# A change to a kernel

A Trainium2 kernel in raw Bass. Each change is traced through the code before it is run; then its result is given, and at the end why.

## The inputs

From the reference program:

~~~python
D_MODEL = 1024
BATCH = 1
SEQ = 128
DEPTH = 2
DEC_BATCH = 1
DEC_SEQ = 512
PAST_LEN = 256
GRID_W = 64
MIX_WIDTH = D_MODEL
ATT_WIDTH = MIX_WIDTH // 2
CONV_WIDTH = MIX_WIDTH - ATT_WIDTH
N_ATT_HEADS = 4
V_HEAD_DIM = ATT_WIDTH // N_ATT_HEADS
QK_HEAD_DIM = V_HEAD_DIM // 2
N_CONV_GROUPS = 8
CONV_K = 3
ROPE_BASE = 10000.0
D_FF = 2816
N_EXPERTS = 8
TOP_K = 2
D_FF_EXPERT = 1408
N_DENSE = (DEPTH + 1) // 2
N_MOE = DEPTH // 2
N_MOD = 6
Q_BLOCK = 128
NORM_EPS = 1e-6
IN_COLS = 3 * ATT_WIDTH + 3 * CONV_WIDTH
kernel_name = 'hybrid_diffattn_shortconv_prefix_dit_step'
_drawn_inputs = setup_inputs
def setup_inputs(seed: int = 0) -> dict:
    key = jax.random.key(seed)
    ks = jax.random.split(key, 21)
    f32 = jnp.float32
    def nrm(k, shape, s):
        return jax.random.normal(k, shape, f32) * s
    return {
        'x_prompt': nrm(ks[0], (BATCH, SEQ, D_MODEL), 1.0),
        'x_sample': nrm(ks[1], (DEC_BATCH, DEC_SEQ, D_MODEL), 1.0),
        'cache_k': nrm(ks[2], (DEC_BATCH, DEPTH, PAST_LEN, N_ATT_HEADS, 2, QK_HEAD_DIM), 1.0),
        'cache_v': nrm(ks[3], (DEC_BATCH, DEPTH, PAST_LEN, N_ATT_HEADS, V_HEAD_DIM), 1.0),
        'c': nrm(ks[4], (DEC_BATCH, D_MODEL), 1.0),
        'c_ctx': nrm(ks[5], (D_MODEL,), 1.0),
        'w_ada': nrm(ks[6], (DEPTH, D_MODEL, N_MOD * D_MODEL), 0.5 * D_MODEL ** -0.5),
        'b_ada': nrm(ks[7], (DEPTH, N_MOD * D_MODEL), 0.01),
        'norm_mix_g': 1.0 + nrm(ks[8], (DEPTH, D_MODEL), 0.02),
        'norm_ffn_g': 1.0 + nrm(ks[9], (DEPTH, D_MODEL), 0.02),
        'w_in': nrm(ks[10], (DEPTH, D_MODEL, IN_COLS), D_MODEL ** -0.5),
        'lambda_qk': nrm(ks[11], (DEPTH, 4, QK_HEAD_DIM), 0.1),
        'subln_g': 1.0 + nrm(ks[12], (DEPTH, V_HEAD_DIM), 0.02),
        'conv_w': nrm(ks[13], (DEPTH, CONV_K, CONV_WIDTH), CONV_K ** -0.5),
        'w_out': nrm(ks[14], (DEPTH, MIX_WIDTH, D_MODEL), MIX_WIDTH ** -0.5),
        'w_gu_dense': nrm(ks[15], (N_DENSE, D_MODEL, 2 * D_FF), D_MODEL ** -0.5),
        'w_down_dense': nrm(ks[16], (N_DENSE, D_FF, D_MODEL), D_FF ** -0.5),
        'w_router': nrm(ks[17], (N_MOE, D_MODEL, N_EXPERTS), D_MODEL ** -0.5),
        'w_gu_moe': nrm(ks[18], (N_MOE, N_EXPERTS, D_MODEL, 2 * D_FF_EXPERT), D_MODEL ** -0.5),
        'w_down_moe': nrm(ks[19], (N_MOE, N_EXPERTS, D_FF_EXPERT, D_MODEL), D_FF_EXPERT ** -0.5),
        'final_g': 1.0 + nrm(ks[20], (D_MODEL,), 0.02),
    }
def setup_inputs(seed=0):
    import zlib
    import numpy as np
    out = dict(_drawn_inputs(seed))
    spreads = {}
    factors = {'norm_mix_g': 2.804,
     'norm_ffn_g': 3.576,
     'subln_g': 24.885,
     'final_g': 8.812,
     'cache_k': 8.0,
     'cache_v': 8.0}
    for name, (base, spread) in spreads.items():
        noise = np.random.default_rng([zlib.crc32(name.encode()), seed]).standard_normal(out[name].shape)
        drawn = base * np.exp(spread * noise) if base else spread * noise
        out[name] = __import__('jax').numpy.asarray(drawn.astype(out[name].dtype))
    for name, factor in factors.items():
        out[name] = (out[name] * factor).astype(out[name].dtype)
    return out
~~~

## The kernel

This version passes the check below. Parts that the changes do not touch are left out, as marked.

~~~python
from contextlib import ExitStack
import concourse.bass as bass
from concourse import mybir
P = 128
D = 1024
KB = D // P
CTX, LAT, PAST = 128, 512, 256
T = CTX + LAT
HALF = T // 2
TT = T // P
NKEY = LAT + PAST
KCOLS = T + PAST
KT = KCOLS // P
LAYERS = 2
HEADS, QK, VH = 4, 64, 128
CONV_BLOCKS = 4
EXPERTS = 8
CAP = 208
ROUNDS = -(-T // CAP)
ST = -(-CAP // P)
ROWS = [min(P, CAP - P * _i) for _i in range(ST)]
FF = 1408
FB = FF // P
EPS = 1e-6
CHUNK = 8 * P
RAW, SPLIT = 6, 3
ADA_CH, IN_CH, OUT_CH, UNIT_CH = 48, 24, 8, 33
LAM_INIT = [0.8 - 0.6 * 2.718281828459045 ** (-0.3 * l) for l in range(LAYERS)]
SWAP = [(i + 16) % 32 for i in range(32)]
F32 = mybir.dt.float32
F32R = mybir.dt.float32r
U32 = mybir.dt.uint32
I32 = mybir.dt.int32
ALU = mybir.AluOpType
ACT = mybir.ActivationFunctionType
AX = mybir.AxisListType.X
SEGMENTS = [(0, slice(0, CTX), slice(0, CTX), 0), (0, slice(CTX, HALF), slice(CTX, HALF), 1),
            (1, slice(0, HALF), slice(HALF, T), 1)]
TOKENS_OF = [(slice(0, CTX), 0), (slice(CTX, T), 1)]
def unit_groups():
    groups = []
    for c in range(2 * FB):
        groups.append((c, c, True, True, [(i, i) for i in range(KB)]))
    pieces = [(d, k) for d in range(KB) for k in range(FB)]
    for c in range(FB):
        part = [(i, *pieces[8 * c + i]) for i in range(8)]
        for d in sorted({p[1] for p in part}):
            mine = [(i, k) for i, dd, k in part if dd == d]
            groups.append((2 * FB + c, 2 * FB + d, mine[0][0] == 0, mine[-1][1] == FB - 1, mine))
    return groups
UNIT = unit_groups()
EXPERT = [("gather", i, i, None) for i in range(2)] + [("turn", i, 2 + i, None) for i in range(ST)] \
    + [("scatter", t, 4 + t, None) for t in range(TT)] + [("gu", c, 12 + c, c) for c in range(2 * FB)] \
    + [("down", k, 34, 2 * FB + k) for k in range(FB)]
EXPERT_BLOCKS = 36
EXPERT_OPERANDS = 2 + FB + ST
GENERAL = ROUNDS * EXPERTS
LAST_E = EXPERTS - 1
PRELOAD = RAW + 2
FAR = 65536.0
START = [("idx", 0, 0)] + [("xt", 0, t) for t in range(TT)]
def main_items():
    out = START + [("tr", 0, 0), ("tr", 0, 1)]
    for e in range(EXPERTS):
        for c in range(2 * FB):
            out.append(("gu", e, c))
            if e < LAST_E and c == 13:
                out.append(("idx", e + 1, 0))
            if e == LAST_E and c in (5, 6):
                out.append(("turn", e, c - 5))
        if e < LAST_E:
            out += [("tr", e + 1, 0), ("tr", e + 1, 1)]
        for k in range(FB):
            out.append(("down", e, k))
            if e == LAST_E and k % 2 == 0 and k // 2 < TT:
                out.append(("comb", e, k // 2))
    return out
def main_plan():
    rows, q, g, n = [], 0, 0, 0
    for kind, e, i in main_items():
        if kind == "comb":
            rows.append((kind, e, i, None, None, None))
            continue
        c = n if kind in ("gu", "down") else None
        rows.append((kind, e, i, q, g if kind != "down" else g - (2 if i else 0), c))
        q += 1
        g += (2 if i == 0 else 0) if kind == "down" else 1
        n += c is not None
    return rows, q, g, n
MAIN, MAIN_Q, MAIN_G, MAIN_N = main_plan()
MAIN_REST = MAIN[1:]
LAST_ORDER = [(0, 0), (1, 0), (0, 1), (1, 1), (2, 0), (2, 1), (3, 0), (3, 1), (4, 0), (4, 1)]
LO_BASE = [0]
for _e in range(EXPERTS):
    LO_BASE.append(LO_BASE[-1] + 2 + FB + (2 * ST if _e == LAST_E else 0))
ADA_FIRST = [("rows", 0, 0), ("rows", 0, 1), ("rows", 1, 0), ("turn", 0, 0), ("norm", 0, 0), ("rows", 1, 1),
             ("spread", 0, 0), ("turn", 1, 0)]
ADA_BLOCK = {("rows", 0): 0, ("rows", 1): 1, ("turn", 0): 2, ("turn", 1): 3, ("norm", 0): 4, ("spread", 0): 4}
QUAD = 4
def mingle(items, groups, allowed):
    ada = [("rows", g, q) for g in groups for q in range(2)]
    spots = [i for i in range(len(items)) if allowed(i)]
    at = {}
    for n, row in enumerate(ada):
        i = n * len(spots) // len(ada)
        at.setdefault(spots[i], []).append(("ada",) + row)
        if row[2] == 1:
            at.setdefault(spots[min(i + 1, len(spots) - 1)], []).append(("ada", "turn", row[1], 0))
    out = []
    for i, item in enumerate(items):
        out.append(item)
        out += at.get(i, [])
    return out
DENSE = mingle([("unit", u, i) for u in range(2) for i in range(len(UNIT))], range(5, 9),
               lambda i: i > 1 and i % len(UNIT) < 2 * FB)
IN_KINDS = [("k", j) for j in range(4)] + [("q", j) for j in range(4)] + [("v", j) for j in range(4)] \
    + [("gc", j) for j in range(4)] + [("xin", j) for j in range(4)] + [("gb", j) for j in range(4)]
IN_SEQ = {l: [] for l in range(LAYERS)}
for _c, (_kind, _j) in enumerate(IN_KINDS):
    for _l in range(LAYERS):
        IN_SEQ[_l].append((_kind, _j))
        if _kind == "gc":
            IN_SEQ[_l].append(("turn", _j))
IN_SEQ[0] = mingle(IN_SEQ[0], range(2, 5), lambda i: i > 0)
IN_SEQ[1] = mingle(IN_SEQ[1], range(9, 12), lambda i: i > 0)
def numbered(seq):
    out, c = [], 0
    for item in seq:
        has = item[0] == "unit" and UNIT[item[2]][2] or item[0] not in ("turn", "unit", "ada")
        out.append((item, c if has else None))
        c += has
    return out, c
def blocks_of(seq):
    at, count, out = {}, 0, []
    for item in seq:
        key = item if item[0] == "ada" else (item[1], UNIT[item[2]][1])
        if key not in at:
            at[key] = count
            count += 1
        out.append(at[key])
    return out, count
IN_ITEMS = {l: numbered(IN_SEQ[l]) for l in range(LAYERS)}
DENSE_ITEMS = numbered(DENSE)
DENSE_BLOCKS = blocks_of(DENSE)
PAD = {}
def plan():
    at, n, q, g = {}, 0, 0, 0
    for l in range(LAYERS):
        items, chunks = IN_ITEMS[l]
        steps = [("ada", 0, len(ADA_FIRST), 5)] if l == 0 else []
        steps += [("norm1", 0, 2 * l, l), ("in", chunks, len(items), len(items)),
                 ("sub", 0, HEADS, None), ("out", OUT_CH, OUT_CH, OUT_CH), ("norm2", 0, 2, 1)]
        if l % 2 == 0:
            steps += [("ffn", DENSE_ITEMS[1], len(DENSE), DENSE_BLOCKS[1])]
        else:
            steps += [("route", 0, 3 + TT, 3 + TT),
                      ("ffn", MAIN_N, MAIN_Q, MAIN_G)]
        for name, dn, dq, dg in steps:
            if dg is None:
                dg = (1 - g) % 4
                PAD[l] = dg
            at[l, name] = (n, q, g)
            n, q, g = n + dn, q + dq, g + dg
    return at
AT = plan()
NORM_AT = [(0, ADA_FIRST.index(("norm", 0, 0)), ADA_BLOCK["norm", 0]), AT[0, "norm2"], AT[1, "norm1"],
           AT[1, "norm2"]]
SPREAD_AT = [ADA_FIRST.index(("spread", 0, 0))] + [_at[1] + 1 for _at in NORM_AT[1:]]
ROWS_AT = [AT[0, "ada"][1] + ADA_FIRST.index(("rows", 0, 0))] + [
    AT[_l, _stage][1] + _i for _l, _stage, _seq in ((0, "in", IN_SEQ[0]), (0, "ffn", DENSE), (1, "in", IN_SEQ[1]))
    for _i, _item in enumerate(_seq) if _item[:2] == ("ada", "rows")]
ROWS_FIRST = [AT[0, "ada"][1] + ADA_FIRST.index(("rows", _g, _q)) for _g in range(2) for _q in range(2)]
STEPS = [(h, t, 0, CTX) if t == 0 else (h, t, CTX, NKEY) for h in range(HEADS) for t in range(TT)]
NS = len(STEPS)
def tails(i):
    return sum(nk > 512 for _, _, _, nk in STEPS[:i + 1])
TAILS = tails(NS - 1)
def hybrid_step(nc, xT, condT, ada_w, in_w, out_w, gu_w, down_w, router_w, b_ada, g_mix, g_ffn, g_fin, lam_qk,
                subln, conv_w, kcT, vc, cos, sin, ident, iota, below, moe_down_w, y, newk, newv):
    with ExitStack() as ctx:
        def sb(name, shape, dt=F32, c=ctx):
            return c.enter_context(nc.sbuf_tensor(name, shape, dt))
        def sem(name):
            return ctx.enter_context(nc.semaphore(name))
        x = sb("x", [P, KB, T])
        with ExitStack() as ops:
            a_hi = sb("a_hi", [P, KB, T], F32R, c=ops)
            a_lo = sb("a_lo", [P, KB, T], F32R, c=ops)
        yab = sb("yab", [P, 2, TT, D])
        ht = yab[:, 0]
        raw = sb("raw", [P, RAW, CHUNK])
        w_hi = sb("w_hi", [P, SPLIT, CHUNK], F32R)
        w_lo = sb("w_lo", [P, SPLIT, CHUNK], F32R)
        st = sb("st", [P, 2, T])
        tt = sb("tt", [P, 2, T])
        sq = sb("sq", [P, 2, T])
        ss = sb("ss", [P, T])
        diag = sb("diag", [P, TT, P])
        rms = sb("rms", [P, HEADS, TT])
        eps = sb("eps", [P, 1])
        cos_s = sb("cos_s", [P, LAT])
        sin_s = sb("sin_s", [P, LAT])
        ones = sb("ones", [P, P])
        idn = sb("idn", [P, P])
        cond = sb("cond", [P, KB, 2])
        cs = sb("cs", [P, KB, 32])
        fold = sb("fold", [P, 2])
        bada = sb("bada", [P, LAYERS, 6 * KB])
        mods = sb("mods", [P, LAYERS, 6 * KB, 2])
        gains = sb("gains", [P, LAYERS, 2, KB, 2])
        gmix = sb("gmix", [P, LAYERS, KB])
        gffn = sb("gffn", [P, LAYERS, KB])
        tsum = sb("tsum", [P, TT])
        trms = sb("trms", [P, TT])
        cond_f = sb("cond_f", [P, ST])
        cond_row = sb("cond_row", [P, ST], U32)
        lp = sb("lp", [P, 2 * QK])
        lsum = sb("lsum", [P, LAYERS, 2])
# ... lines 219 to 287 left out
            before = sb("before", [P, TT + 1, EXPERTS], c=moe)
# ... lines 289 to 302 left out
        ps = ctx.enter_context(nc.psum_tensor("ps", [P, 4, 2, 512], F32))
        S = ps[:, 0:3].rearrange("p a b c -> p a (b c)")
        PT = ps[:, 3].rearrange("p b c -> p (b c)")[:, 0:NKEY]
        OT = ps[:, 3, 1, NKEY - 512:512].rearrange("p (a b) -> p a b", a=2)
# ... lines 307 to 320 left out
        ada_full = sem("ada_full")
        pro_full = [sem(f"pro_full{i}") for i in range(3)]
        cs_ready = sem("cs_ready")
        mod_ready = sem("mod_ready")
        x_new = sem("x_new")
        sq_done = sem("sq_done")
        ss_add = sem("ss_add")
        root_done = sem("root_done")
        diag_ready = sem("diag_ready")
        att_sum = sem("att_sum")
        att_ms = sem("att_ms")
        xn_done = sem("xn_done")
        h_done = sem("h_done")
        ahi_done = sem("ahi_done")
        alo_done = sem("alo_done")
        kq_raw = sem("kq_raw")
        kq_ready = sem("kq_ready")
        vt_ready = sem("vt_ready")
        gcx_ready = sem("gcx_ready")
        conv_ready = sem("conv_ready")
        vtok_ready = sem("vtok_ready")
        row_done = sem("row_done")
        lam_sum = sem("lam_sum")
        lam_exp = sem("lam_exp")
        scores_done = sem("scores_done")
        max_done = sem("max_done")
        exp_done = sem("exp_done")
        comb_done = sem("comb_done")
        scores_even = sem("scores_even")
        tr_done = sem("tr_done")
        tr_tail = sem("tr_tail")
        pt_tail = sem("pt_tail")
        pt_ready = sem("pt_ready")
        pv_done = sem("pv_done")
        att_ready = sem("att_ready")
        att_sq = sem("att_sq")
        att_root = sem("att_root")
        att_norm = sem("att_norm")
        silu_done = sem("silu_done")
        gate_sum = sem("gate_sum")
        up_sum = sem("up_sum")
        gate_part = sem("gate_part")
        up_part = sem("up_part")
        t_done = sem("t_done")
        dv_ready = sem("dv_ready")
        ev_ready = sem("ev_ready")
        lgT_ready = sem("lgT_ready")
        mask_ready = sem("mask_ready")
        most_ready = sem("most_ready")
        gates_set = sem("gates_set")
        gates_hi = sem("gates_hi")
        gates_ready = sem("gates_ready")
        ht_done = sem("ht_done")
        ht_out = sem("ht_out")
        tok_set = sem("tok_set")
        tok_hi = sem("tok_hi")
        tok_ready = sem("tok_ready")
        slots_ready = sem("slots_ready")
        gx_in = sem("gx_in")
        ey_ready = sem("ey_ready")
        ey_free = sem("ey_free")
        yg_out = sem("yg_out")
        zeroed = sem("zeroed")
        places_ready = sem("places_ready")
        xt_done = sem("xt_done")
        xt_sum = sem("xt_sum")
        gate_set = sem("gate_set")
        gate_out = sem("gate_out")
        rows_in = sem("rows_in")
        cond_ready = sem("cond_ready")
        gate_of_in = sem("gate_of_in")
        ey_scaled = sem("ey_scaled")
        x_added = sem("x_added")
        row_scaled = sem("row_scaled")
        tsum_done = sem("tsum_done")
        trms_ready = sem("trms_ready")
        early_in = sem("early_in")
        late_rows = sem("late_rows")
        weighed = sem("weighed")
        comb_ready = sem("comb_ready")
        hst_in = [sem(f"hst_in{i}") for i in range(2)]
        hst_hi = sem("hst_hi")
        hst_lo = sem("hst_lo")
        rcol_set = sem("rcol_set")
        rank_moved = sem("rank_moved")
        sel_ready = sem("sel_ready")
        selT_ready = sem("selT_ready")
        gslot_ready = sem("gslot_ready")
        yblk = sem("yblk")
        out_done = sem("out_done")
        k_out = sem("k_out")
        v_out = sem("v_out")
        FC0 = 2 * FB
        h_rows = nc.dram_tensor("h_rows", (T, D), F32, kind="Internal").ap()
        gates_d = nc.dram_tensor("gates_d", (2, D), F32, kind="Internal").ap()
        y_rows = nc.dram_tensor("y_rows", (LAST_E * CAP, D), F32, kind="Internal").ap()
        block = ctx.enter_context(nc.Block())
        count = 0
        operand = {}
        for l in range(LAYERS):
            for what, k in (("h1", KB), ("cat", KB), ("h2", KB), ("act", 2 * FB if l % 2 == 0 else 0)):
                if l % 2 and what == "h2":
                    k = 0
                operand[l, what] = count
                count += k
        @block.sync
        def _(sp):
            def load(n, src, it=0, per=0):
                if n >= RAW:
                    sp.wait_ge(lo_done, n - RAW + 1 + per * it)
                sp.dma_start(raw[:, n % RAW, :], src).then_inc(raw_full[n % RAW], 16)
            def load_cache(l):
                sp.dma_start(kT[:, :, T:KCOLS], kcT[l]).then_inc(cache_in[l], 16)
                sp.dma_start(vtok[:, TT:KT, :], vc[l]).then_inc(cache_in[l], 16)
            def quad(l, grp, q):
                return ada_w[l, KB * grp + QUAD * q:KB * grp + QUAD * (q + 1)].rearrange("c p d -> p c d")
            def load_rows(u, l, grp, q):
                sp.wait_ge(mm_done, ROWS_AT[u - 1] + 1)
                sp.dma_start(ada_raw[:], quad(l, grp, q)).then_inc(ada_full, 16)
            sp.dma_start(cond[:], condT).then_inc(cond_in, 16)
            sp.dma_start(ada_raw[:], quad(0, 0, 0)).then_inc(ada_full, 16)
            for dst, src in ((bada, b_ada), (idn, ident), (gmix, g_mix)):
                sp.dma_start(dst[:], src).then_inc(consts_in, 16)
            for kb in range(KB):
                sp.dma_start(x[:, kb, :], xT[:, kb, :]).then_inc(x_in[kb], 16)
                if kb == KB // 2 - 1:
                    sp.dma_start(ada_pro[:, 0], quad(0, 0, 1)).then_inc(pro_full[0], 16)
            for q in range(2):
                sp.dma_start(ada_pro[:, 1 + q], quad(0, 1, q)).then_inc(pro_full[1 + q], 16)
            n, u = 0, 1
            late = [(gffn, g_ffn), (subg, subln), (convw, conv_w), (cos_s, cos), (sin_s, sin),
                    (wr, router_w), (iot, iota), (bel, below), (lq, lam_qk.partition_broadcast(P))]
            for l in range(LAYERS):
                w = 0
                for item, c in IN_ITEMS[l][0]:
                    if c == RAW:
                        if l == 0:
                            sp.wait_ge(mm_done, ROWS_FIRST[-1] + 1)
                            for dst, src in late:
                                sp.dma_start(dst[:], src).then_inc(late_in, 16)
                        else:
                            sp.wait_ge(pv_done, l * NS)
                            sp.wait_ge(mm_done, AT[l, "norm1"][1])
                        load_cache(l)
                    if item[:2] == ("ada", "rows"):
                        load_rows(u, item[2] // 6, item[2] % 6, item[3])
                        u += 1
                    elif c is not None:
                        load(n, in_w[l, w])
                        n, w = n + 1, w + 1
                for c in range(OUT_CH):
                    load(n, out_w[l, c])
                    n += 1
                sp.wait_ge(kq_raw, 8 * l + 4)
                sp.dma_start(newk[l], kT[:, :, 0:CTX]).then_inc(k_out, 16)
                sp.wait_ge(vt_ready, 4 * (l + 1))
                sp.dma_start(newv[l], vT[:, :, 0:CTX]).then_inc(v_out, 16)
                if l % 2 == 0:
                    sp.wait_ge(alo_done, operand[l, "cat"] + KB)
                    for item, c in DENSE_ITEMS[0]:
                        if item[:2] == ("ada", "rows"):
                            load_rows(u, item[2] // 6, item[2] % 6, item[3])
                            u += 1
                        elif c is not None:
                            half, cc = item[1], UNIT[item[2]][0]
                            load(n, gu_w[2 * FB * half + cc] if cc < 2 * FB else down_w[half, cc - 2 * FB])
                            n += 1
                else:
                    def load_rows_of_gates():
                        sp.wait_ge(mm_done, AT[l, "ffn"][1] + len(START))
                        sp.wait_ge(gate_out, 32)
                        for c in range(2):
                            sp.dma_start(gate_rows[:, c, :], gates_d[c].partition_broadcast(P)).then_inc(rows_in, 16)
                        sp.dma_start(gfin_row, g_fin.partition_broadcast(P)).then_inc(rows_in, 16)
                    def store_tokens():
                        for t in range(TT):
                            for hf in range(2):
                                cols = slice(512 * hf, 512 * (hf + 1))
                                sp.wait_ge(yblk, 2 * t + hf + 1)
                                sp.dma_start(y[t * P:(t + 1) * P, cols], x_tok[:, t, cols]).then_inc(out_done, 16)
                    def source(e, cc):
                        return gu_w[2 * FB * (2 + e) + cc] if cc < 2 * FB else moe_down_w[e, cc - 2 * FB]
                    def experts(first):
                        with sp.Fori(0, EXPERTS // 2) as it:
                            for c in range(PRELOAD, 2 * UNIT_CH + PRELOAD):
                                load(n + c, source(2 * it + c // UNIT_CH, c % UNIT_CH), first + it, 2 * UNIT_CH)
                    sp.wait_ge(gate_set, 1)
                    with nc.allow_non_contiguous_dma("one value per feature, once"):
                        for c in range(2):
                            sp.dma_start(gates_d[c].rearrange("(k p) -> p k", p=P), mods[:, l, 5 * KB:6 * KB, c])\
                                .then_inc(gate_out, 16)
                    for c in range(PRELOAD):
                        if c == RAW:
                            for t in range(TT):
                                sp.wait_ge(ht_done, t + 1)
                                sp.dma_start(h_rows[t * P:(t + 1) * P, :], ht[:, t, :]).then_inc(ht_out, 16)
                        load(n + c, source(0, c))
                    sp.wait_ge(most_ready, 1)
                    with sp.If(sp.value_load(most_i[0:1, 0:1], min_val=0, max_val=T) > CAP):
                        load_rows_of_gates()
                        for t in range(TT):
                            if t >= 2:
                                sp.wait_ge(hst_lo, t - 1)
                            sp.dma_start(hst[:, t % 2, :], h_rows[t * P:(t + 1) * P, :]).then_inc(hst_in[t % 2], 16)
                        with sp.Fori(0, ROUNDS) as r:
                            experts(EXPERTS // 2 * r)
                        store_tokens()
                    with sp.Else():
                        for c in range(PRELOAD, MAIN_N):
                            if c == 2 * UNIT_CH:
                                load_rows_of_gates()
                            load(n + c, source(c // UNIT_CH, c % UNIT_CH))
                        store_tokens()
            sp.wait_ge(out_done, 16 * 2 * TT)
            sp.wait_ge(k_out, 16 * LAYERS)
            sp.wait_ge(v_out, 16 * LAYERS)
        @block.tensor
        def _(pe):
            def open_block(g, it=0, per=0):
                if g >= 4:
                    pe.wait_ge(blk_free, g - 3 + per * it)
            def product(out, wsl, opnd_hi, opnd_lo, first, last):
                s, i = wsl
                whi = w_hi[:, s, i * P:(i + 1) * P]
                wlo = w_lo[:, s, i * P:(i + 1) * P]
                for w, o, f, e in ((whi, opnd_hi, first, False), (whi, opnd_lo, False, False),
                                   (wlo, opnd_hi, False, last)):
                    for hf in range(2):
                        ins = nc.tensor.matmul(out[:, hf, 0:HALF], w, o[:, hf * HALF:(hf + 1) * HALF],
                                               start=f, stop=e)
                return ins
            def project_out(l, opnd):
                n0, q0, g0 = AT[l, "out"]
                order = [4, 5, 6, 7, 0, 1, 2, 3]
                for c in range(2, OUT_CH):
                    pe.wait_ge(lo_done, n0 + c + 1)
                    open_block(g0 + c)
                    for j, k in enumerate(order):
                        ins = product(ps[:, (g0 + c) % 4], ((n0 + c) % SPLIT, k), a_hi[:, k, :], a_lo[:, k, :],
                                      j == 0, j == KB - 1)
                    ins.then_inc(mm_done, 1)
            def sums_of(g, col, parts):
                for t in range(TT):
                    for squares in parts:
                        ins = nc.tensor.matmul(ps[:, g % 4, 0, col + t:col + t + 1], squares[:, t * P:(t + 1) * P],
                                               ones[:, 0:1], start=squares is parts[0], stop=squares is parts[-1])
                ins.then_inc(mm_done, 1)
            def spread(g, d):
                for hf in range(2):
                    ins = nc.tensor.matmul(ps[:, g % 4, hf, 0:HALF], ones[:], d[:, hf * HALF:(hf + 1) * HALF],
                                           start=True, stop=True)
                ins.then_inc(mm_done, 1)
            def norm_sums(i):
                n0, q0, g0 = NORM_AT[i]
                open_block(g0)
                pe.wait_ge(ss_add, KB * (i + 1))
                sums_of(g0, 0, [ss[:], sq[:, (KB - 1) % 2, :]])
            def norm_spread(i):
                pe.wait_ge(diag_ready, i + 1)
                spread(NORM_AT[i][2], diag[:].rearrange("p t c -> p (t c)"))
            def weigh_conditions(src, g, q, first, last):
                for hf in range(2):
                    for j in range(QUAD):
                        ins = nc.tensor.matmul(ps[32 * j:32 * (j + 1), g % 4, hf, :], cs[:, QUAD * q + j, :],
                                               src[:, j, hf * 512:(hf + 1) * 512], start=first, stop=last)
                ins.then_inc(mm_done, 1)
            def turn_rows(g, count):
                pe.wait_ge(row_done, count)
                open_block(g)
                for j in range(KB):
                    ins = nc.tensor.matmul(ps[:, g % 4, 0, 2 * j:2 * j + 2], mrow[:, j * P:(j + 1) * P], fold[:],
                                           start=True, stop=True)
                ins.then_inc(mm_done, 1)
            def two_blocks(blocks, opnd, order, j0=0, j1=KB):
                if j0 == 0:
                    for n, g in blocks:
                        pe.wait_ge(lo_done, n + 1)
                        open_block(g)
                for j in range(j0, j1):
                    k = order[j]
                    pe.wait_ge(alo_done, opnd + j + 1)
                    for n, g in blocks:
                        ins = product(ps[:, g % 4], (n % SPLIT, k), a_hi[:, k, :], a_lo[:, k, :], j == 0, j == KB - 1)
                        if j == KB - 1:
                            ins.then_inc(mm_done, 1)
            pe.wait_ge(ones_set, 1)
            for l in range(LAYERS):
                if l == 0:
                    n0, q0, g0 = AT[l, "ada"]
                    pe.wait_ge(cs_ready, 1)
                    for kind, grp, q in ADA_FIRST:
                        g = g0 + ADA_BLOCK[kind, grp]
                        if (kind, grp, q) == ("rows", 0, 0):
                            pe.wait_ge(ada_full, 16)
                            weigh_conditions(ada_raw, g, q, True, False)
                        elif kind == "rows":
                            pe.wait_ge(pro_full[2 * grp + q - 1], 16)
                            weigh_conditions(ada_pro[:, 2 * grp + q - 1], g, q, q == 0, q == 1)
                        elif kind == "norm":
                            norm_sums(0)
                        elif kind == "spread":
                            norm_spread(0)
                        else:
                            pe.wait_ge(fold_ready, 1)
                            turn_rows(g, grp + 1)
                    u = 1
                else:
                    norm_sums(2 * l)
                    norm_spread(2 * l)
                n0, q0, g0 = AT[l, "in"]
                two_blocks([(n0, g0), (n0 + 1, g0 + 1)], operand[l, "h1"], list(range(KB)))
                for b, (item, c) in enumerate(IN_ITEMS[l][0]):
                    if b < 2:
                        continue
                    kind, j = item[0], item[1]
                    if kind == "ada":
                        if item[1] == "turn":
                            turn_rows(g0 + b, item[2] + 1)
                        else:
                            open_block(g0 + b)
                            pe.wait_ge(ada_full, 16 * (u + 1))
                            weigh_conditions(ada_raw, g0 + b, item[3], True, True)
                            u += 1
                        continue
                    if kind != "turn":
                        pe.wait_ge(lo_done, n0 + c + 1)
                    open_block(g0 + b)
                    if kind == "turn":
                        pe.wait_ge(vt_ready, 4 * l + j + 1)
                        for t in range(TT):
                            ins = nc.tensor.transpose(ps[:, (g0 + b) % 4, t // 4, (t % 4) * P:(t % 4 + 1) * P],
                                                      vT[:, j, t * P:(t + 1) * P], idn[:])
                    else:
                        for k in range(KB):
                            ins = product(ps[:, (g0 + b) % 4], ((n0 + c) % SPLIT, k), a_hi[:, k, :], a_lo[:, k, :],
                                          k == 0, k == KB - 1)
                    ins.then_inc(mm_done, 1)
                if l == 0:
                    pe.wait_ge(late_in, 16 * 9)
                pe.wait_ge(blk_free, g0 + len(IN_SEQ[l]))
                pe.wait_ge(kq_ready, 8 * (l + 1))
                pe.wait_ge(cache_in[l], 32)
                pe.wait_ge(vtok_ready, 4 * (l + 1))
                def scores(*ms):
                    todo = []
                    for m in ms:
                        if m >= 2 * NS:
                            continue
                        if m >= 3:
                            pe.wait_ge(exp_done, 2 * l * NS + m - 2)
                        nk = STEPS[m // 2][3]
                        todo += [(c0, m, min(nk, c0 + 512), min(nk, c0 + 512) == nk) for c0 in range(0, nk, 512)]
                    for c0, m, c1, last in sorted(todo):
                        h, t, k0, nk = STEPS[m // 2]
                        rows = slice(QK * (m % 2), QK * (m % 2 + 1))
                        ins = nc.tensor.matmul(S[:, m % 3, c0:c1], qT[rows, h, t * P:(t + 1) * P],
                                               kT[rows, h, k0 + c0:k0 + c1], start=True, stop=True)
                        if last:
                            ins.then_inc(scores_done if m % 2 else scores_even, 1)
                def weigh_values(i):
                    h, t, k0, nk = STEPS[i]
                    pe.wait_ge(pt_ready, l * NS + i + 1)
                    for j in range(nk // P):
                        ins = nc.tensor.matmul(OT[:, i % 2, :], pT[:, i % 2, j * P:(j + 1) * P],
                                               vtok[:, k0 // P + j, h * VH:(h + 1) * VH],
                                               start=(j == 0), stop=(j == nk // P - 1))
                    ins.then_inc(pv_done, 1)
                def turn_weights(i, j0, j1, done):
                    for j in range(j0, j1):
                        ins = nc.tensor.transpose(PT[:, j * P:(j + 1) * P], pr[:, i % 2, 0, j * P:(j + 1) * P], idn[:])
                    ins.then_inc(done, 1)
                on0, oq0, og0 = AT[l, "out"]
                order = [4, 5, 6, 7, 0, 1, 2, 3]
                def first_chunks(cs_, j0, j1):
                    for j in range(j0, j1):
                        k = order[j]
                        pe.wait_ge(alo_done, operand[l, "cat"] + j + 1)
                        for c in cs_:
                            ins = product(ps[:, (og0 + c) % 4], ((on0 + c) % SPLIT, k), a_hi[:, k, :], a_lo[:, k, :],
                                          j == 0, j == KB - 1)
                            if j == KB - 1:
                                ins.then_inc(mm_done, 1)
                scores(0, 1)
                scores(2)
                for i, (h, t, k0, nk) in enumerate(STEPS):
                    scores(2 * i + 3, 2 * i + 4)
                    if i == NS - 1:
                        pe.wait_ge(exp_done, 2 * (l + 1) * NS - 2)
                        pe.wait_ge(lo_done, on0 + 1)
                        first_chunks([0], 0, HEADS)
                    pe.wait_ge(comb_done, l * NS + i + 1)
                    if i > 0:
                        pe.wait_ge(pt_ready, l * NS + i)
                    if i > 1:
                        pe.wait_ge(att_ready, l * NS + i - 1)
                    if nk > 512:
                        turn_weights(i, 4, nk // P, tr_tail)
                    turn_weights(i, 0, min(4, nk // P), tr_done)
                    if i > 0:
                        if nk > 512:
                            pe.wait_ge(pt_tail, TAILS * l + tails(i))
# ... lines 722 to 801 left out
                    def scatter(g, t, hf, u):
                        for st_ in range(ST):
                            rows = slice(0, ROWS[st_])
                            for part in (ey_hi, ey_lo):
                                ins = nc.tensor.matmul(ps[:, g % 4, hf, :], selT[rows, u, st_, t * P:(t + 1) * P],
                                                       part[rows, st_, hf * 512:(hf + 1) * 512],
                                                       start=(st_ == 0 and part is ey_hi),
                                                       stop=(st_ == ST - 1 and part is ey_lo))
                        return ins
# ... lines 811 to 833 left out
                    def turn_slots(slot, i, e):
                        slots = slice(i * P, i * P + ROWS[i])
                        for t in range(TT):
                            nc.tensor.transpose(ps[0:ROWS[i], slot, t // 4, (t % 4) * P:(t % 4 + 1) * P],
                                                sel[:, t, slots].bitcast(F32), idn[:])
                        for t in range(TT):
                            ins = nc.tensor.matmul(ps[0:ROWS[i], slot, 1, 256:258], sel[:, t, slots],
                                                   grouped[:, t, e, :], start=(t == 0), stop=(t == TT - 1))
                        return ins
                    def turn_stream(slot, t):
                        for k in range(KB):
                            ins = nc.tensor.transpose(ps[:, slot, k // 4, (k % 4) * P:(k % 4 + 1) * P],
                                                      x[:, k, t * P:(t + 1) * P], idn[:])
                        return ins
# ... lines 848 to 932 left out
                    def experts(first):
                        with pe.Fori(0, EXPERTS // 2) as it:
                            for u in range(2):
                                expert(u, it, first + it)
# ... lines 937 to 961 left out
            def split_hi(n, q, it=0, pern=0, perq=0):
                s = n % SPLIT
                act.wait_ge(raw_full[n % RAW], 16 * (n // RAW + 1) + 16 * (pern // RAW) * it)
                if q > 0:
                    act.wait_ge(mm_done, q + perq * it)
                nc.scalar.activation(w_hi[:, s, :], raw[:, n % RAW, :], ACT.Copy).then_inc(hi_done, 1)
            def square(i, kb, dst_sem=sq_done):
                m = KB * i + kb
                if i == 0:
                    act.wait_ge(x_in[kb], 16)
                else:
                    act.wait_ge(x_new, KB * (i - 1) + kb + 1)
                if m >= 2:
                    act.wait_ge(ss_add, m - 1)
                nc.scalar.activation(sq[:, m % 2, :], x[:, kb, :], ACT.Square).then_inc(dst_sem, 1)
            def root(i, width):
                n0, q0, g0 = NORM_AT[i]
                act.wait_ge(mm_done, q0 + 1)
                nc.scalar.activation(rms[:, 0, :], ps[:, g0 % 4, 0, 0:TT], ACT.Sqrt,
                                     bias=eps[:, 0:1], scale=1.0 / width).then_inc(root_done, 1)
# ... lines 982 to 998 left out
            def take_rows(grp, g0):
                nc.scalar.activation(mrow.rearrange("p (a b) -> p a b", a=2),
                                     ps[:, (g0 + ADA_BLOCK["rows", grp]) % 4, :, :], ACT.Copy).then_inc(row_done, 1)
# ... lines 1002 to 1045 left out
                def exponentials(m):
                    i, s = m // 2, m % 2
                    nk = STEPS[i][3]
                    act.wait_ge(max_done, 2 * l * NS + m + 1)
                    if i >= 2:
                        act.wait_ge(tr_done, l * NS + i - 1)
                    nc.scalar.activation(pr[:, i % 2, s, 0:nk], S[:, m % 3, 0:nk], ACT.Exp,
                                         bias=nbias[:, m % 4:m % 4 + 1],
                                         accum_out=rsum[:, STEPS[i][0], STEPS[i][1], s:s + 1])\
                        .then_inc(exp_done, 1)
                def take_tail(i):
                    nk = STEPS[i][3]
                    if i >= 2:
                        act.wait_ge(pv_done, l * NS + i - 1)
                    if nk > 512:
                        act.wait_ge(tr_tail, TAILS * l + tails(i))
                        nc.scalar.activation(pT[:, i % 2, 512:nk], PT[:, 512:nk], ACT.Copy).then_inc(pt_tail, 1)
                def take_transposed(i):
                    nk = STEPS[i][3]
                    act.wait_ge(tr_done, l * NS + i + 1)
                    nc.scalar.activation(pT[:, i % 2, 0:min(nk, 512)], PT[:, 0:min(nk, 512)], ACT.Copy)\
                        .then_inc(pt_ready, 1)
                def square_head(h):
                    act.wait_ge(att_ready, l * NS + (h + 1) * TT)
                    if h >= 2:
                        act.wait_ge(att_sum, HEADS * l + h - 1)
                    nc.scalar.activation(sq[:, h % 2, :], att[:, h, :], ACT.Square).then_inc(att_sq, 1)
# ... lines 1073 to 1141 left out
                    def slots_of(slot, u, i):
                        rows = slice(0, ROWS[i])
                        nc.scalar.activation(selT[rows, u, i, 0:512], ps[rows, slot, 0, :], ACT.Copy)
                        nc.scalar.activation(selT[rows, u, i, 512:T], ps[rows, slot, 1, 0:T - 512], ACT.Copy)
                        nc.scalar.activation(gsl[rows, u, i, :], ps[rows, slot, 1, 256:258], ACT.Copy)\
                            .then_inc(selT_ready, 1)
                    def gathered(slot, i):
                        nc.scalar.activation(
                            hg[:, 4 * i:4 * i + 4, 0, :].rearrange("p (a k) c -> p a k c", a=2),
                            ps[:, slot, :, 0:2 * CAP].rearrange("p a (k c) -> p a k c", k=2), ACT.Copy)\
                            .then_inc(ahi_done, 1)
                    def last_outputs_hi():
                        for hf in range(2):
                            for st_ in range(ST):
                                rows, cols = slice(0, ROWS[st_]), slice(512 * hf, 512 * (hf + 1))
                                act.wait_ge(ey_scaled, ST * hf + st_ + 1)
                                nc.scalar.activation(ey_hi[rows, st_, cols], ey[rows, st_, cols], ACT.Copy)\
                                    .then_inc(ahi_done, 1)
                    def token_roots():
                        for t in range(TT):
                            act.wait_ge(x_added, t + 1)
                            nc.scalar.activation(yab[:, 1, t, :], x_tok[:, t, :], ACT.Square,
                                                 accum_out=tsum[:, t:t + 1]).then_inc(tsum_done, 1)
                            act.wait_ge(tsum_done, t + 1)
                            nc.scalar.activation(trms[:, t:t + 1], tsum[:, t:t + 1], ACT.Sqrt, bias=eps[:, 0:1],
                                                 scale=1.0 / D).then_inc(trms_ready, 1)
                    def outputs_hi(g, u):
                        for st_ in range(ST):
                            rows = slice(0, ROWS[st_])
                            nc.scalar.activation(ey_hi[rows, st_, :].rearrange("p (a b) -> p a b", a=2),
                                                 ps[rows, (g + st_) % 4], ACT.Copy,
                                                 scale=gslot[rows, u, st_:st_ + 1]).then_inc(ahi_done, 1)
# ... lines 1174 to 1267 left out
                    def experts(first):
                        with act.Fori(0, EXPERTS // 2) as it:
                            for u in range(2):
                                expert(u, it, first + it)
# ... lines 1272 to 1286 left out
        def _(pool):
# ... lines 1288 to 1290 left out
            def fetch_rows(e):
                pool.wait_ge(slots_ready, e + 1)
                for st_ in range(ST):
                    nc.gpsimd.indirect_dma_start(
                        gx[0:ROWS[st_], st_, :], None, h_rows,
                        bass.IndirectOffsetOnAxis(ap=slot_row[0:ROWS[st_], st_:st_ + 1], axis=0),
                        bounds_check=T - 1, oob_is_err=False).then_inc(gx_in, 16)
            def put_rows(e):
                pool.wait_ge(ey_ready, ST * (e + 1))
                for st_ in range(ST):
                    r0 = e * CAP + st_ * P
                    nc.gpsimd.dma_start(y_rows[r0:r0 + ROWS[st_], :], ey[0:ROWS[st_], st_, :]).then_inc(yg_out, 16)
            def fetch_outputs(places, experts, done):
                for t in range(TT):
                    for o in range(2):
                        if 2 * t + o == 5:
                            pool.wait_ge(done, 16 * (2 * t + o))
                        nc.gpsimd.indirect_dma_start(
                            yab[:, o, t, :], None, y_rows[0:experts * CAP, :],
                            bass.IndirectOffsetOnAxis(ap=places[:, o, t:t + 1], axis=0),
                            bounds_check=experts * CAP - 1, oob_is_err=False).then_inc(done, 16)
            def move_rows():
                pool.wait_ge(ht_out, 16 * TT)
                fetch_rows(0)
                fetch_rows(1)
# ... lines 1316 to 1359 left out
            def link(ins):
                chain[0] += 1
                ins.then_inc(dve_step, 1)
                dve.wait_ge(dve_step, chain[0])
            def split_lo(n, it=0, pern=0):
                s = n % SPLIT
                dve.wait_ge(hi_done, n + 1 + pern * it)
                nc.vector.tensor_tensor(w_lo[:, s, :], raw[:, n % RAW, :], w_hi[:, s, :].bitcast(F32), ALU.subtract)\
                    .then_inc(lo_done, 1)
            def lo_part(dst, full, hi, done):
                dve.wait_ge(ahi_done, done)
                nc.vector.tensor_tensor(dst, full, hi.bitcast(F32), ALU.subtract).then_inc(alo_done, 1)
            def reciprocal_root(i):
                dve.wait_ge(root_done, i + 1)
                link(nc.vector.reciprocal(rms[:, 0, :], rms[:, 0, :]))
                diagonal(diag[:], 0).then_inc(diag_ready, 1)
            def diagonal(dst, h):
                return nc.vector.tensor_tensor(dst, idn[:].unsqueeze(1).broadcast_to([P, TT, P]),
                                               rms[:, h, :].unsqueeze(2).broadcast_to([P, TT, P]), ALU.mult)
            def halves(a):
                return a.rearrange("p (a b) -> p a b", a=2)
# ... lines 1381 to 1397 left out
            def residual(l, g, gate, d, x_sem=None):
                for n, (hf, cols, toks, c) in enumerate(SEGMENTS):
                    ins = nc.vector.scalar_tensor_tensor(x[:, d, toks], ps[:, g % 4, hf, cols],
                                                         mods[:, l, gate * KB + d, c:c + 1], x[:, d, toks],
                                                         op0=ALU.mult, op1=ALU.add)
                ins.then_inc(blk_free, 1)
                if x_sem is not None:
                    dve.wait_ge(blk_free, g + 1)
                    dve.sem_inc(x_sem, 1)
# ... lines 1407 to 1435 left out
            def lambda_sums(l):
                link(nc.vector.tensor_tensor(lp[:, 0:QK], lq[:, l, 0:QK], lq[:, l, QK:2 * QK], ALU.mult))
                link(nc.vector.tensor_tensor(lp[:, QK:], lq[:, l, 2 * QK:3 * QK], lq[:, l, 3 * QK:], ALU.mult))
                nc.vector.tensor_reduce(lsum[:, l, :], lp[:].rearrange("p (a b) -> p a b", a=2), AX, ALU.add)\
                    .then_inc(lam_sum, 1)
                link(nc.vector.tensor_scalar(subgs[:, l:l + 1], subg[:, l:l + 1], 1.0 - LAM_INIT[l], None,
                                             ALU.mult))
            def token_numbers():
                link(nc.vector.tensor_tensor(lp[:], iot[:, 0:P], idn[:], ALU.mult))
                link(nc.vector.tensor_reduce(pcol[:], lp[:], AX, ALU.add))
                nc.vector.tensor_scalar(tokf[:], iot[:, 0:TT], float(P), pcol[:, 0:1], ALU.mult, ALU.add)\
                    .then_inc(tok_set, 1)
# ... lines 1448 to 1528 left out
                def row_max(m):
                    if m >= 2 * NS:
                        return
                    dve.wait_ge(scores_done if m % 2 else scores_even, l * NS + m // 2 + 1)
                    nc.vector.tensor_reduce(nbias[:, m % 4:m % 4 + 1], S[:, m % 3, 0:STEPS[m // 2][3]], AX, ALU.max,
                                            negate=True).then_inc(max_done, 1)
                def take_output(i):
                    h, t, _, _ = STEPS[i]
                    dve.wait_ge(pv_done, l * NS + i + 1)
                    nc.vector.tensor_copy(att[:, h, t * P:(t + 1) * P], OT[:, i % 2, :]).then_inc(att_ready, 1)
                def sum_head(h):
                    dve.wait_ge(att_sq, HEADS * l + h + 1)
                    nc.vector.tensor_reduce(ssq[:, h, :], sq[:, h % 2, :].rearrange("p (t c) -> p t c", c=VH), AX, ALU.add)\
                        .then_inc(att_sum, 1)
# ... lines 1543 to 1572 left out
                def scale_head(h):
                    each = att[:, h, :].rearrange("p (t c) -> p t c", c=VH)
                    nc.vector.tensor_tensor(each, each, rms[:, h, :].unsqueeze(2).broadcast_to([P, TT, VH]), ALU.mult)\
                        .then_inc(att_norm, 1)
# ... lines 1577 to 1629 left out
                    def token_rows(b):
                        dve.wait_ge(ht_done, (0 if b == 1 else b - 2) + 1)
                        dve.sem_inc(blk_free, 1)
# ... lines 1633 to 1669 left out
                    def selection(e, count):
                        nc.vector.tensor_copy(rcol[:], rank[:, :, e]).then_inc(rcol_set, 1)
                        dve.wait_ge(rcol_set, count + 1)
                        for t in range(TT):
                            ins = nc.vector.tensor_scalar(sel[:, t, :], iot[:], rcol[:, t:t + 1], None, ALU.is_equal)
                        ins.then_inc(sel_ready, 1)
                    def gathered_lo(slot, i, done):
                        dve.wait_ge(ahi_done, done)
                        four = slice(4 * i, 4 * i + 4)
                        nc.vector.tensor_tensor(
                            hg[:, four, 1, :].rearrange("p (a k) c -> p a k c", a=2),
                            ps[:, slot, :, 0:2 * CAP].rearrange("p a (k c) -> p a k c", k=2),
                            hg[:, four, 0, :].bitcast(F32).rearrange("p (a k) c -> p a k c", a=2),
                            ALU.subtract).then_inc(alo_done, 1)
                        dve.wait_ge(alo_done, done)
                        dve.sem_inc(blk_free, 1)
                    def slot_gates(u):
                        nc.vector.tensor_tensor(gslot[:, u, :], gsl[:, u, :, 0], gsl[:, u, :, 1], ALU.add)\
                            .then_inc(gslot_ready, 1)
# ... lines 1689 to 1721 left out
                    def add_tokens(t, g, q):
                        dve.wait_ge(mm_done, q)
                        dve.wait_ge(xt_sum, t + 1)
                        nc.vector.tensor_tensor(x_tok[:, t, :].rearrange("p (a b) -> p a b", a=2),
                                                x_tok[:, t, :].rearrange("p (a b) -> p a b", a=2), ps[:, g % 4],
                                                ALU.add).then_inc(x_added, 1)
                        dve.wait_ge(x_added, t + 1)
                        dve.sem_inc(blk_free, 1)
                    def gated_tokens(t, g, q, count):
                        dve.wait_ge(mm_done, q)
                        row = gate_rows[:, min(t, 1), :].rearrange("p (a b) -> p a b", a=2)
                        nc.vector.tensor_tensor(tmp_row.rearrange("p (a b) -> p a b", a=2), ps[:, g % 4], row,
                                                ALU.mult).then_inc(row_scaled, 1)
                        dve.wait_ge(row_scaled, count + 1)
                        dve.sem_inc(blk_free, 1)
                        nc.vector.tensor_tensor(x_tok[:, t, :], x_tok[:, t, :], tmp_row, ALU.add).then_inc(row_scaled, 1)
                        dve.wait_ge(row_scaled, count + 2)
                    def final_tokens(t):
                        dve.wait_ge(trms_ready, t + 1)
                        link(nc.vector.reciprocal(trms[:, t:t + 1], trms[:, t:t + 1]))
                        for hf in range(2):
                            cols = slice(512 * hf, 512 * (hf + 1))
                            nc.vector.scalar_tensor_tensor(x_tok[:, t, cols], x_tok[:, t, cols], trms[:, t:t + 1],
                                                           gfin_row[:, cols], op0=ALU.mult, op1=ALU.mult)\
                                .then_inc(yblk, 1)
# ... lines 1747 to 1905 left out
                    def experts(first):
                        with dve.Fori(0, EXPERTS // 2) as it:
                            for u in range(2):
                                expert(u, it, first + it)
# ... lines 1910 to 1941 left out
def kernel(**inputs):
# ... lines 1943 to 1945 left out
    def arr(a):
        return np.ascontiguousarray(a)
    def cols(w):
        *lead, k, n = w.shape
        w = w.reshape(*lead, k // P, P, n // P, P)
        r = len(lead)
        return arr(w.transpose(*range(r), r + 2, r + 1, r, r + 3)).reshape(*lead, n // P, P, k)
    I = {k: np.asarray(v) for k, v in inputs.items()}
# ... lines 1954 to 1959 left out
    order = [4 + j for j in range(4)] + [j for j in range(4)] + [8 + j for j in range(4)] \
# ... lines 1961 to 1972 left out
    def feat(a):
        a = a.reshape(*a.shape[:-1], -1, P)
        return arr(np.moveaxis(a, -1, 0))
# ... lines 1976 to 1997 left out
    args = [nc.dram_tensor(n, a.shape, mybir.dt.from_np(a.dtype), kind="ExternalInput").ap()
            for n, a in arrays.items()]
    outs = [("y", (T, D)), ("newk", (LAYERS, P, HEADS, CTX)), ("newv", (LAYERS, P, HEADS, CTX))]
    args += [nc.dram_tensor(n, s, F32, kind="ExternalOutput").ap() for n, s in outs]
# ... lines 2002 to 2008 left out
~~~

## The check

Each version is built for the chip and then run in the instruction-level simulator with its race detector on. The run must end, and the outputs must be finite and agree with the reference within bounds. A version can fail by a data race, a semaphore race, a deadlock, NaN or inf, wrong values, a read of memory that it has not written, or a refusal by the build. The simulator fills memory that was never written with NaN and refuses most reads of bytes that still belong to an earlier tile.

## Change 1, to the kernel above

~~~diff
--- before.py
+++ after.py
@@ -15,7 +15,7 @@
 HEADS, QK, VH = 4, 64, 128
 CONV_BLOCKS = 4
 EXPERTS = 8
-CAP = 208
+CAP = 144
 ROUNDS = -(-T // CAP)
 ST = -(-CAP // P)
 ROWS = [min(P, CAP - P * _i) for _i in range(ST)]
@@ -518,6 +518,7 @@
                     sp.wait_ge(most_ready, 1)
                     with sp.If(sp.value_load(most_i[0:1, 0:1], min_val=0, max_val=T) > CAP):
                         load_rows_of_gates()
+                        sp.wait_ge(ht_out, 16 * TT)
                         for t in range(TT):
                             if t >= 2:
                                 sp.wait_ge(hst_lo, t - 1)
~~~

### Trace

1. Hunk 1 changes `CAP` from 208 to 144. `ROUNDS` goes from 4 to 5, `ST` stays 2, `ROWS` goes from [128, 80] to [128, 16], and `GENERAL` goes from 32 to 40. It touches `sel`, `selT`, `hg`, `gx`, `ey`, `y_rows`, the gather columns of `ps`, and the branch threshold. Hunk 2 adds `sp.wait_ge(ht_out, 16 * TT)` in the If branch, after `load_rows_of_gates()` and before the `hst` loads from `h_rows`.

2. Which branch runs? The reference has `TOP_K = 2`, 8 experts and T = 640, hence 1280 assignments and a mean of 160 per expert. The fullest expert therefore holds at least 160, and `most_i > 144` is true for every input. The general path, with its `Fori(0, ROUNDS)`, now always runs. The Else body is still built.

3. Do five rounds cover all slots? 5 × 144 = 720, and no expert can have more than 640 tokens. Round 0 takes ranks 0..143, round 2 takes 288..431 and round 4 takes 576..719. A round with no token for an expert gives all-zero selection columns, so its scatter adds zero. Coverage is complete, provided the unseen rank step uses `CAP`.

4. Are the shapes legal? In `turn_slots`, i = 1 gives `slots = slice(128, 144)` and output `ps[0:16, ...]`, starting at partition 0. The transposes use bank 0 columns 0..511 and bank 1 columns 0..127, while the gates use 256..257. `slots_of` copies `ps[rows, slot, 1, 0:128]`, a disjoint range. `gathered` reads `0:2 * CAP` = 288 columns, under 512. In `scatter`, st_ = 1 has a contraction over 16 partitions with start only at st_ = 0, `ey_hi`, and stop at st_ = 1, `ey_lo`. Every start partition is 0.

5. Do smaller buffers leave unwritten rows? `outputs_hi` writes `ey_hi[0:16, 1]`, and `scatter` reads `part[0:16, 1]`. `selT` is written and read through the same `ROWS`, and `gsl` is written through them. The sum in `slot_gates` takes all partitions of `gsl[:, u, :, 0]`, including rows 16..127 of slot tile 1. The passing code already leaves rows 80..127 there, so whatever initial fill exists decides this; that setup is left out. The consumer `gslot[rows, u, st_]` uses only the written rows, so undefined rows reach no output through it.

6. Is the new wait reachable? Before the branch, `for c in range(PRELOAD)` goes through c = 0..7. At c == 6 it issues five stores `h_rows[t * P:(t + 1) * P, :]`, each adding 16 to `ht_out`. These depend on `ht_done` 1..5, and all are issued before `most_ready` is awaited. Their total is exactly 80. The wait demands nothing later on this queue, so it adds no cycle.

7. Does it order the DRAM read? The Trainium skill's DMA page says that DMAs on one queue are not ordered, and that the full completion count proves the data landed. Without this wait the first `hst` load could read unfinished `h_rows`. At 80 all five stores are complete. The wait also ends their reads of `ht`, should `hst` share those bytes.

8. Are the `hst` loads sound? t = 0 and t = 1 use slots 0 and 1. t = 2 waits for `hst_lo` 1, t = 3 for 2 and t = 4 for 3. Slot 0's semaphore reaches 16, 32, 48, each after the previous tile's low split, so increments in flight do not mix.

9. Do ring counts survive round 5? `per` = 66, and 66 is divisible by both RAW 6 and SPLIT 3. `first + it` runs 0..19. At 19, c = 73, the load waits for `lo_done` n + 73 − 5 + 1254 = n + 1322, two more than the 1320 chunks. `PRELOAD = RAW + 2` implies that the split runs two chunks ahead. The expert code that does it is left out, and nothing there is printed as depending on 4 rounds.

10. Is the trailing source in bounds? At it = 3, c = 66..73 gives `gu_w[22 * 10 + 0..7]`, eight chunks past expert 7. Whether `gu_w` is padded with expert 0's first chunks is in the omitted host code. Every round's handover to expert 0 needs precisely such padding.

11. Do block counts align? A general expert has 36 blocks, divisible by 4, and 15 operands (2 + 11 + 2), both independent of the new width. `load_rows_of_gates` waits for six items of `START`; the general PE prologue is left out. `store_tokens` waits for `yblk` 1..10 and issues ten stores, matching `out_done` 160.

12. No printed line produces a fault. The riskiest new access is the now-live read of `h_rows` into `hst`, closed by `sp.wait_ge(ht_out, 16 * TT)`. The remaining risk is that the whole general path is now live, with much of its body unprinted. The forecast is a pass, with moderate confidence.

Verdict before the run: it passes the check (chance of passing: 64 in 100).

### Result

The version passed the check.

## Why change 1 passed

A near version failed with a data race:

~~~text
RaceCondition: Single-core race (core 0)
READ(h_rows) without proper synchronization with prior op WRITE(h_rows) that updates ht_out to 16, but this READ only waited on ht_out >= 0. Both are SDMA packets (numbered per (queue, engine) ring, over the whole run, in the order their producers registered them): prior is packets on HWDGE queue of SP (qSPDynamicHW) engines 0,1,2,3,4,5,6,7,8,9,10,11,12,13,14,15 (#191 on engine 0); current is packets on HWDGE queue of SP (qSPDynamicHW) engines 0,1,2,3,4,5,6,7,8,9,10,11,12,13,14,15 (#201 on engine 0): same ring (engine 0), but no packet from #191 up to (not including) #201 carries DMB, and a bi [cut]
[cut]
~~~

From that version to this one:

~~~diff
--- before.py
+++ after.py
@@ -519,4 +519,5 @@
                     with sp.If(sp.value_load(most_i[0:1, 0:1], min_val=0, max_val=T) > CAP):
                         load_rows_of_gates()
+                        sp.wait_ge(ht_out, 16 * TT)
                         for t in range(TT):
                             if t >= 2:
~~~

With two choices for each of 640 tokens, 1280 assignments fall on 8 experts, a mean of 160. Some expert must exceed `CAP` = 144, so the test `> CAP` sends the kernel into the If branch. The place most easily broken there is `h_rows`. SP stores `ht` to it in five DMAs and later loads it back into `hst` on the same queue.

The rule comes from the Trainium skill's DMA page: issue order on a queue does not order a read after an earlier DMA's write, and only the full completion count shows that the data landed. Five stores of 16 make 80, and `sp.wait_ge(ht_out, 16 * TT)` waits for exactly that before the first load. All five stores are issued before the branch, so the wait cannot block itself.

The near version differs by that one line. Its message names READ(h_rows) against WRITE(h_rows), with `ht_out` waited only to 0, both on `qSPDynamicHW`. The other printed wait, `pool.wait_ge(ht_out, 16 * TT)`, holds the Pool queue, not SP.

The kernel at `CAP` = 208 also lacks the SP wait. It likely passed because no expert exceeded 208 and the If branch was not taken; the routed counts are not printed.

The trace in hindsight. The forecast was right. Step 7 decided it, with step 2 showing that the branch is always entered and step 6 that the wait can be met. 

Steps 5, 9 and 10 left doubts resting on unseen lines: the fill of `gsl` rows 16 to 127 in slot tile 1, the split that runs two chunks ahead to meet `n + 1322`, and the eight chunks past expert 7. Step 3 also assumed that the unseen rank step uses `CAP`, and step 11 left the general prologue unseen. The pass settles these for the simulator on the tested input, not for the chip.

To carry over. When a changed threshold makes a rarely taken branch live, check each DRAM read in it for a wait, on the issuing queue, for the full completion count of the DMAs that wrote those bytes.
